# A change to a kernel

A Trainium2 kernel in raw Bass. Each change is traced through the code before it is run; then its result is given, and at the end why.

## The inputs

From the reference program:

~~~python
D_MODEL = 2048
BATCH = 1
SEQ = 256
DEPTH = 1
PLE_DIM = 256
MIX_WIDTH = D_MODEL
HG_KEY = 128
HG_VAL = 128
HG_WIDTH = MIX_WIDTH // 2
HG_HEADS = HG_WIDTH // HG_KEY
ATT_HEAD_DIM = 128
ATT_WIDTH = MIX_WIDTH - HG_WIDTH
ATT_HEADS = ATT_WIDTH // ATT_HEAD_DIM
DILATED_BRANCHES = ((128, 1), (512, 4), (2048, 16))
ATT_BLOCK = 128
CHUNK = 64
D_FF = 5632
CONV_WIDTH = 3
EPS = 1e-6
IN_SIZES = (HG_WIDTH, HG_WIDTH, HG_WIDTH, HG_WIDTH, ATT_WIDTH, ATT_WIDTH, ATT_WIDTH)
IN_COLS = sum(IN_SIZES)
MEM_LEN = 256
HEAD_DIM = 128
N_CONV_GROUPS = 4
CONV_W = N_CONV_GROUPS * HEAD_DIM
CONV_K = 31
N_FOX_HEADS = 8
FOX_W = N_FOX_HEADS * HEAD_DIM
N_MEM_HEADS = 4
MEM_W = N_MEM_HEADS * HEAD_DIM
MIX_W = CONV_W + FOX_W + MEM_W
Q_BLOCK = 128
FORGET_BIAS_INIT = 2.0
D_IN = 3 * CONV_W + 4 * FOX_W + N_FOX_HEADS + 2 * MEM_W
_drawn_inputs = setup_inputs
def setup_inputs(seed=0):
    out = dict(first_inputs(seed))
    for name, value in second_inputs(seed + 1).items():
        if name != "x":
            out[name + "_2"] = value
    return out
def setup_inputs(seed=0):
    import zlib
    import numpy as np
    out = dict(_drawn_inputs(seed))
    spreads = {}
    factors = {'conv_b': 3.489,
     'mem_2': 3.391,
     'norm_g_2': 4.972,
     'mem_norm_g_2': 8.0,
     'b_f_2': 64.0,
     'conv_b_2': 39.043,
     'conv_ln_g_2': 42.152,
     'conv_ln_b_2': 171.871,
     'w_mem_kv_2': 3.228}
    for name, (base, spread) in spreads.items():
        noise = np.random.default_rng([zlib.crc32(name.encode()), seed]).standard_normal(out[name].shape)
        drawn = base * np.exp(spread * noise) if base else spread * noise
        out[name] = __import__('jax').numpy.asarray(drawn.astype(out[name].dtype))
    for name, factor in factors.items():
        out[name] = (out[name] * factor).astype(out[name].dtype)
    return out
~~~

## The kernel

This version passes the check below. Parts that the changes do not touch are left out, as marked.

~~~python
from contextlib import ExitStack
import numpy as np
import concourse.bass as bass
from concourse import mybir
F32 = mybir.dt.float32
F32R = mybir.dt.float32r
BF16 = mybir.dt.bfloat16
U8 = mybir.dt.uint8
ALU = mybir.AluOpType
ACT = mybir.ActivationFunctionType
AX_X = mybir.AxisListType.X
P = 128
T = 256
D = 2048
KT = D // P
HEADS = 8
MEM_HEADS = 4
GROUPS = 4
# ... lines 19 to 23 left out
NS = 4
# ... lines 25 to 28 left out
FOX_ROWS = 2 * PARTS * HEADS
QUARTERS = 4
# ... lines 31 to 35 left out
G_UP, U_UP = 80, 80
G_DOWN, U_DOWN = 168, 168
G_PE = 232
G_PG, U_PG = 234, 184
# ... lines 40 to 57 left out
class Chain:
    def __init__(self, eng, sem):
        self.eng, self.sem, self.base, self.j = eng, sem, 0, 0
    def link(self, ins):
        self.j += 1
        ins.then_inc(self.sem, 1)
        self.eng.wait_ge(self.sem, self.base + self.j)
    def enter(self, i, per):
        self.start, self.per = self.base + self.j, per
        self.base, self.j = self.start + i * per, 0
    def leave(self, n):
        assert self.j == self.per, f"{self.sem}: {self.j} steps in the loop's body, {self.per} stated"
        self.base, self.j = self.start + n * self.per, 0
def build(nc, a, out):
    with ExitStack() as ctx:
        def sem(name):
            return ctx.enter_context(nc.semaphore(name))
# ... lines 75 to 80 left out
        def over(name, region_at, offset, shape, dt=F32):
            return nc.alloc_sbuf_tensor_at(name, shape, dt, offset=region_at + offset)
# ... lines 83 to 98 left out
        rstd = sb("rstd", [P, T])
        acc = sb("acc", [P, T])
# ... lines 101 to 104 left out
        mult = sb("mult", [P, 3 * P], BF16)
# ... lines 106 to 110 left out
        a_at = at[0]
# ... lines 112 to 114 left out
        KB = 1024
# ... lines 116 to 155 left out
        var = work0("var", [P, T])
        sm = work0("sm", [P, 3 * P])
        pT = work0("pT", [P, 3 * P])
        mixed = over("mixed", big_at, 64 * KB, [P, KT, T])
        sq1 = over("sq1", big_at, 80 * KB, [P, T])
        mem_again = over("mem_again", big_at, 48 * KB, [P, KT, T])
        first_up = over("first_up", big_at, 82 * KB, [P, 2, T])
# ... lines 163 to 168 stand in the diff
        pg_x = over("pg_x", big_at, 48 * KB, [P, 2, T])
        pg_s = over("pg_s", big_at, 50 * KB, [P, 2, T])
        xs_y = big[:, 0:KT, :]
        xs_cv = big[:, 40:44, :]
        w2 = [32 * KB]
        def work2(name, shape):
            t = over(name, big_at, w2[0], shape)
            w2[0] += (int(np.prod(shape[1:])) * 4 + 31) // 32 * 32
            assert w2[0] <= 80 * KB
# ... lines 178 to 206 left out
        sq3 = sq4[:, 0, :]
        h4 = over("h4", a_at, 0, [P, KT, T])
        o_out = over("o_out", a_at, 16 * KB, [P, KT, T])
        assert at[0] <= nc.sbuf_top, at[0] - nc.sbuf_top
        ps = ctx.enter_context(nc.psum_tensor("ps", [P, 2, 2 * T], F32))
        ps_lev = ctx.enter_context(nc.psum_tensor("ps_lev", [P, 2, 2, T], F32))
        ps_sc = ctx.enter_context(nc.psum_tensor("ps_sc", [P, 2 * T], F32))
        ps_t = ctx.enter_context(nc.psum_tensor("ps_t", [P, 2 * T], F32))
        bank_a = ctx.enter_context(nc.psum_tensor("bank_a", [P, 2 * T], F32))
        ps_a, ps_cross = bank_a[:, 0:T], bank_a[:, T:T + P]
# ... lines 217 to 223 stand in the diff
                S[name] = sem(name)
            return S[name]
        once = {name: (kind, n + 1) for kind, names in (
            ("summed", ("x_summed", "mixed_summed", "h1_summed", "mem_summed", "y_summed", "h3_summed", "uc_summed",
                        "usq_summed", "h4_summed")),
# ... lines 229 to 237 stand in the diff
            return s(kind), n
# ... lines 239 to 246 stand in the diff
        def step(name, n):
            kind, before = steps[name]
            return s(kind), n + before
        w_landed = [sem(f"w_landed{i}") for i in range(NS)]
        w_hi, w_lo, w_used = sem("w_hi"), sem("w_lo"), sem("w_used")
        part_made, small_ready, out_free = sem("part_made"), sem("small_ready"), sem("out_free")
        vector_step, scalar_step, pool_step = sem("vector_step"), sem("scalar_step"), sem("pool_step")
# ... lines 254 to 256 left out
        def output_made(eng, g, o, last, before):
            eng.wait_ge(*((w_used, g + 1) if o == last else (part_made, before + o + 1)))
        block = ctx.enter_context(nc.Block())
# ... lines 260 to 268 left out
        def quarter(c):
            return slice(c * KT // QUARTERS, (c + 1) * KT // QUARTERS)
        def column(name, i, n=1):
            return vec[:, bass.ds(V[name] + i, n)]
        @block.sync
        def _(sp):
            def load(g, source, slot):
                if not (isinstance(g, int) and g < NS):
                    sp.wait_ge(w_used, g - (NS - 1))
# ... lines 278 to 286 left out
            def constant(dst, name, done="consts_in"):
                full = tuple(slice(None) for _ in dst.shape)
                sp.dma_start(dst[full], a[name]).then_inc(s(done), 16)
# ... lines 290 to 318 left out
            sp.wait_ge(w_used, G_DOWN)
# ... lines 320 to 327 left out
            for c in range(QUARTERS):
                sp.wait_ge(*(s("o_ready"), c + 1) if c < QUARTERS - 1 else (s("o_last"), 1))
                sp.dma_start(out[:, quarter(c), :], o_out[:, quarter(c), :]).then_inc(s("out_done"), 16)
            sp.wait_ge(s("out_done"), QUARTERS * 16)
        @block.scalar
        def _(act):
            chain = Chain(act, scalar_step)
            link = chain.link
            def hi(start, i, per, j, cells=KT):
                slot = (start + j) % NS
                act.wait_ge(w_landed[slot], i * (16 * per // NS) + 16 * ((start + j) // NS + 1))
                act.activation(whi[:, slot, 0:cells * P], stage[:, slot, 0:cells * P], ACT.Copy).then_inc(w_hi, 1)
            def evac(u, b, ahead=0):
                act.wait_ge(w_used, u + ahead + 1)
                act.wait_ge(out_free, u + 1)
                act.activation(small[:, b, :], ps[:, b, T:2 * T], ACT.Copy).then_inc(small_ready, 1)
            def inverse_root(t, waits, done):
                act.wait_ge(*waits)
                link(act.activation(t, t, ACT.Ln))
                act.activation(t, t, ACT.Exp, scale=-0.5).then_inc(done, 1)
            def norm(t, name):
                inverse_root(t, event(name + "_ms"), event(name + "_norm")[0])
            def split_hi(dst, src, done, scale=1.0):
                act.activation(dst, src, ACT.Copy, scale=scale).then_inc(step(done, 0)[0] if done in steps else s(done), 1)
            for c in range(QUARTERS):
                act.dma_start(x_in[:, x_part(c)], a["xT"][:, x_part(c)]).then_inc(s(f"x_in{c}"), 16)
            act.wait_ge(out_free, 2)
            act.activation(dummy[:, 1:2], dummy[:, 0:1], ACT.Copy).then_inc(small_ready, 2)
            for c in range(QUARTERS):
                act.wait_ge(s(f"x_in{c}"), 16)
                act.activation(squares[:, quarter(c), :], h[:, quarter(c), :], ACT.Square).then_inc(step("x_squared", 0)[0], 1)
                act.wait_ge(s("xg"), (c + 1) * KT // QUARTERS)
                act.activation(act_a[:, quarter(c), 0:T], xg[:, quarter(c), :], ACT.Copy).then_inc(s("xs_x_hi"), 1)
            act.wait_ge(w_landed[2], 16)
            act.activation(whi[:, 2, :], stage[:, 2, :], ACT.Copy).then_inc(w_hi, 3)
# ... lines 363 to 373 left out
            def attention_out(n):
                wait(act, "att_out", n + 1)
                act.activation(xs_mix[:, bass.ds(HEADS + n, 1), 0:T], ps_b.unsqueeze(1), ACT.Copy).then_inc(s("att_hi"), 1)
            def recurrence_out(n):
                wait(act, "o_done", n + 1)
                act.activation(xs_mix[:, bass.ds(n, 1), 0:T], osb[:, :].unsqueeze(1), ACT.Copy).then_inc(s("o_hi"), 1)
            def sigmoid(e, x, lin, done, i):
                wait(act, lin, i + 1)
                act.activation(e[:, :], x[:, :], ACT.Sigmoid).then_inc(s(done), 1)
            def turned(dst, ready, done, i):
                wait(act, ready, i + 1)
                act.activation(dst[:, :, :], ps_t[:, 0:T].rearrange("p (a b) -> p a b", a=2), ACT.Copy).then_inc(s(done), 1)
# ... lines 386 to 389 left out
            def cross(i):
                wait(act, "lev_ready", i * 5 + 5)
                act.activation(sT[:, P:2 * P], ps_cross, ACT.Copy).then_inc(s("cross_ready"), 1)
            def recurrence_squared(i):
                wait(act, "hg_out", i + 1)
                act.activation(osq[:, :], ps_a, ACT.Square).then_inc(s("osq_ready"), 1)
# ... lines 396 to 491 left out
            recurrence_out(HEADS - 1)
            for j in range(4):
                evac(U_OUT + j, (j + 1) % 2)
                hi(G_OUT, 0, 0, j + 3)
            with act.Fori(0, 3) as i:
                for j in range(4):
                    evac(U_OUT + 4 + 4 * i + j, (j + 1) % 2)
# ... lines 499 to 505 stand in the diff
                act.activation(mixed[:, quarter(c), :], h[:, quarter(c), :], ACT.Square).then_inc(step("h1_sq", 0)[0], 1)
            evac(U_FILL, 1)
            hi(G_FILL, 0, 0, 3)
            split_h1(0)
            square_h1(0)
            evac(U_FILL + 1, 0)
# ... lines 512 to 520 left out
            def first_tap(block, b):
                w = [vec[:, bass.ds(V["conv"] + 4 * block + c, 1)] for c in (2, 3)]
# ... lines 523 to 525 left out
            def split_gated(pair):
                act.wait_ge(s("gv_done"), pair + 1)
                act.activation(big[:, bass.ds(pair, 1), 0:T], cy[:, 1:2, :], ACT.Copy).then_inc(s("xs_g_hi"), 1)
            def mlp_pairs(i, first=False, last=False):
                for q in range(2):
                    u = U_UP + 4 * i + 2 * q
                    pair = 2 * i + q
                    if first and not q:
                        hi(G_UP, 0, 4, 3)
                        for n, bank in enumerate(wide_banks):
                            act.wait_ge(w_used, u + n + 1)
                            act.wait_ge(out_free, u + n + 1)
                            act.activation(small[:, n, :], bank[:, T:2 * T], ACT.Copy).then_inc(small_ready, 1)
# ... lines 539 to 549 left out
                    else:
                        evac(u, 0)
                        hi(G_UP, i, 4, 2 * q + 3, DOWN_CELLS if last and q else KT)
                        split_gated(pair - 1)
                        first_tap(2 * pair, 0)
                        evac(u + 1, 1)
                        hi(G_UP, i, 4, 2 * q + 4, DOWN_CELLS if last else KT)
                    first_tap(2 * pair + 1, 1)
                    act.wait_ge(s("gate_conv"), pair + 1)
# ... lines 559 to 562 left out
            mlp_pairs(FT // 2 - 1, last=True)
            split_gated(FT - 1)
            norm(acc[:, :], "mem")
            def down_pair(i, last=False):
                for j in range(8):
                    if j % 4 == 3:
                        act.wait_ge(w_used, G_DOWN + 8 * i + j + 1)
                        act.wait_ge(out_free, U_DOWN + 2 * i + j // 4 + 1)
# ... lines 571 to 576 stand in the diff
            act.wait_ge(s("p_in"), 16)
            for k in range(2):
                split_hi(xs_p[:, k, 0:T], p_raw[:, k, :], "xs_p_hi")
            down_pair(KT // 2 - 1, last=True)
# ... lines 581 to 600 stand in the diff
            def split_h3(k):
                act.wait_ge(s("h3_ready"), k + 1)
                act.activation(act_a[:, bass.ds(k, 1), 0:T], h[:, bass.ds(k, 1), :], ACT.Copy,
                               scale=column("norm_g_2", k)).then_inc(s("xs_n_hi"), 1)
            def gate_blocks(i, first=False):
                for j in range(4):
                    k = 4 * i + j
                    evac(U_PG + k, j % 2, G_PG - U_PG)
                    hi(G_PG, i, 4, j + 3)
                    act.wait_ge(out_free, U_PG + k + 3)
# ... lines 611 to 632 left out
            act.activation(z1[:, :], z1[:, :], ACT.Exp, scale=-1.0).then_inc(event("z_exp")[0], 1)
            act.wait_ge(*event("z_exp"))
            act.activation(z1[:, :], z1[:, :], ACT.Ln, bias=1.0).then_inc(event("z_ln")[0], 1)
            def fox_turned(n):
                wait(act, "fp_turned", n + 1)
                act.activation(fpT[:, 0:3 * P], ps_t[:, 0:3 * P], ACT.Copy).then_inc(s("fpT_ready"), 1)
            def fox_out(n):
                wait(act, "fo_done", n + 1)
                act.activation(xs_y[:, bass.ds(GROUPS + n, 1), 0:T], fo[:, :].unsqueeze(1), ACT.Copy).then_inc(s("fo_hi"), 1)
            def tap_column(tap, k):
                return vec[:, bass.ds(V["taps"] + k * TAPS + tap, 1)]
            def first_taps():
                act.wait_ge(s("u_ready"), GROUPS)
                for k in range(GROUPS):
                    act.activation(uc[:, k, :], upad[:, k, 0:T], ACT.Identity, scale=tap_column(0, k),
                                   bias=column("conv_b_2", k)).then_inc(s("product_made"), 1)
# ... lines 649 to 655 left out
            def fox_head(i, before=None):
# ... lines 657 to 682 left out
                act.activation(fvtok[:, :, :], ps_b.rearrange("p (a b) -> p a b", a=2), ACT.Copy).then_inc(s("fvtok_ready"), 1)
# ... lines 684 to 691 left out
            def memory_turned(n):
                act.wait_ge(s("mp_turned"), n + 1)
                act.activation(fpT[:, :], ps_t[:, :], ACT.Copy).then_inc(s("mpT_ready"), 1)
            def memory_out(n):
                act.wait_ge(s("mo_done"), n + 1)
                act.activation(xs_y[:, GROUPS + HEADS + n, 0:T], fo[:, :], ACT.Copy).then_inc(s("mo_hi"), 1)
            for n in range(MEM_HEADS):
# ... lines 699 to 714 left out
                act.activation(fvtok[:, :, :], ps_b.rearrange("p (a b) -> p a b", a=2), ACT.Copy).then_inc(s("mvtok_ready"), 1)
            act.wait_ge(s("cl_ready"), GROUPS)
            act.activation(usq[:, :, :], uc[:, :, :], ACT.Tanh, scale=0.5).then_inc(event("cl_sig")[0], 1)
            for k in range(GROUPS):
# ... lines 719 to 722 left out
                if k == 0:
                    act.wait_ge(*event("cs_ready"))
                    act.activation(xs_cv[:, :, 0:T], uc[:, :, :], ACT.Copy).then_inc(s("xs_cv_hi"), 1)
# ... lines 726 to 745 left out
        def _(dve):
# ... lines 747 to 758 left out
            def scaled(u, b, dst, done, by=None, factor=None):
# ... lines 760 to 872 left out
            def first_head():
                u = U_MIX
                dve.tensor_tensor(hfx[:, :], first_outputs[0], rstd[:, :], ALU.mult).then_inc(s("hf_lin"), 1)
                dve.tensor_tensor(hqx[:, :], first_outputs[1], rstd[:, :], ALU.mult).then_inc(s("hq_lin"), 1)
# ... lines 877 to 990 left out
            for j in range(4):
                add(U_OUT + j, (j + 1) % 2, dst=mixed[:, j, :])
                lo(G_OUT, 0, 0, j + 3)
            with dve.Fori(0, 3) as i:
                for j in range(4):
                    add(U_OUT + 4 + 4 * i + j, (j + 1) % 2, dst=mixed[:, bass.ds(4 + 4 * i + j, 1), :].squeeze(1))
                    lo(G_OUT + 4, i, 4, j + 3)
            dve.wait_ge(*event("mixed_summed"))
            mean_square(ps_a, rstd[:, :], "mixed_ms")
# ... lines 1000 to 1013 stand in the diff
                    dve.scalar_tensor_tensor(out=act_a[:, k, T:2 * T], in0=h[:, k, :], scalar=column("ln_ffn_pre", k),
                                             in1=act_a[:, k, 0:T].bitcast(F32), op0=ALU.mult, op1=ALU.subtract)\
                       .then_inc(s("xs_u"), 1)
            dve.wait_ge(s("x_back"), QUARTERS * 16)
            h1_made(0)
            split_h1(0)
            add(U_FILL, 1, dst=mkv[:, 0, :])
            lo(G_FILL, 0, 0, 3)
            h1_made(1)
# ... lines 1023 to 1025 left out
            h1_made(2)
            h1_made(3)
# ... lines 1028 to 1032 left out
            def conv(block, b, done):
# ... lines 1034 to 1037 left out
                dve.scalar_tensor_tensor(out=cy[:, b, :], in0=upb[:, b, 0:T], scalar=w[0], in1=cy[:, b, :],
                                         op0=ALU.mult, op1=ALU.add).then_inc(s(done), 1)
            def gate(pair):
                conv(2 * pair + 1, 1, "val_conv")
                dve.wait_ge(s("gelu_done"), pair + 1)
                dve.wait_ge(s("val_conv"), pair + 1)
                dve.tensor_tensor(cy[:, 1, :], cy[:, 1, :], gl[:, :], ALU.mult).then_inc(s("gv_done"), 1)
            def split_gated(pair):
                dve.wait_ge(s("xs_g_hi"), pair + 1)
                dve.tensor_tensor(big[:, bass.ds(pair, 1), T:2 * T], cy[:, 1:2, :],
                                  big[:, bass.ds(pair, 1), 0:T].bitcast(F32), ALU.subtract).then_inc(s("xs_g"), 1)
            def mlp_pairs(i, first=False, last=False):
                for q in range(2):
                    u = U_UP + 4 * i + 2 * q
                    pair = 2 * i + q
                    if first and not q:
                        for n, bank in enumerate(wide_banks):
                            dve.wait_ge(small_ready, u + n + 1)
                            dve.tensor_tensor(first_up[:, n, :], bank[:, 0:T], small[:, n, :], ALU.add).then_inc(out_free, 1)
# ... lines 1057 to 1087 left out
            def down_pair(i, last=False):
                for j in range(8):
                    if j % 4 == 3:
                        add(U_DOWN + 2 * i + j // 4, j // 4, dst=y[:, bass.ds(2 * i + j // 4, 1), :].squeeze(1))
                    if not (last and j >= 6):
                        lo(G_DOWN, i, 8, j + 3, KT if last and j + 3 >= 8 else DOWN_CELLS)
# ... lines 1094 to 1099 left out
            down_pair(KT // 2 - 1, last=True)
            def split_h2(c):
                dve.wait_ge(s("xs_h_hi"), c + 1)
                dve.tensor_tensor(xs_h[:, quarter(c), T:2 * T], h[:, quarter(c), :],
                                  xs_h[:, quarter(c), 0:T].bitcast(F32), ALU.subtract).then_inc(s("xs_h"), 1)
            lo(G_PE, 0, 0, 1)
            dve.wait_ge(*event("y_summed"))
            mean_square(ps_a, rstd[:, :], "y_ms")
# ... lines 1108 to 1121 stand in the diff
            def gated(k, b):
                dve.wait_ge(s("pg_sig"), k + 1)
                link(dve.tensor_tensor(pg_s[:, b:b + 1, :], pg_s[:, b:b + 1, :], pe_out[:, bass.ds(k, 1), :], ALU.mult))
                dve.tensor_tensor(h[:, bass.ds(k, 1), :], h[:, bass.ds(k, 1), :], pg_s[:, b:b + 1, :], ALU.add)\
                   .then_inc(s("h3_ready"), 1)
            def split_h3(k):
                dve.wait_ge(s("xs_n_hi"), k + 1)
                dve.scalar_tensor_tensor(out=act_a[:, bass.ds(k, 1), T:2 * T], in0=h[:, bass.ds(k, 1), :],
                                         scalar=column("norm_g_2", k), in1=act_a[:, bass.ds(k, 1), 0:T].bitcast(F32),
                                         op0=ALU.mult, op1=ALU.subtract).then_inc(s("xs_n"), 1)
            def gate_blocks(i, first=False):
                for j in range(4):
                    k = 4 * i + j
                    add(U_PG + k, j % 2, dst=pg_x[:, j % 2, :])
                    if j or not first:
                        gated(k - 1, (j - 1) % 2)
                    lo(G_PG, i, 4, j + 3)
# ... lines 1139 to 1149 left out
            for n in range(GROUPS):
                u = U_CONV + 2 * n
                add(u, 0)
                if n == 0:
# ... lines 1154 to 1158 left out
                    dve.tensor_tensor(wfg[:, :, :], wfg[:, :, :],
                                      column("norm_g_2", 0, KT).unsqueeze(2).to_broadcast([P, KT, FOX_ROWS]), ALU.mult).then_inc(event("wfg_ready")[0], 1)
# ... lines 1161 to 1180 left out
            def forget_gate():
                dve.wait_ge(*event("z_ln"))
# ... lines 1183 to 1196 left out
            def fox_split(n):
                wait(dve, "fo_hi", n + 1)
                dve.tensor_tensor(xs_y[:, bass.ds(GROUPS + n, 1), T:2 * T], fo[:, :].unsqueeze(1),
                                  xs_y[:, bass.ds(GROUPS + n, 1), 0:T].bitcast(F32), ALU.subtract).then_inc(s("fo_split"), 1)
# ... lines 1201 to 1283 left out
            dve.wait_ge(*event("cl_sig"))
# ... lines 1285 to 1311 left out
            def out2(i, j, ahead):
# ... lines 1313 to 1316 left out
                dve.wait_ge(out_free, u + 3)
# ... lines 1318 to 1328 left out
            dve.wait_ge(*step("h4_gain", KT - 1))
            for c in range(QUARTERS - 1):
                dve.tensor_tensor(o_out[:, quarter(c), :], h4[:, quarter(c), :], by_norm, ALU.mult).then_inc(s("o_ready"), 1)
        @block.gpsimd
        def _(pool):
            chain = Chain(pool, pool_step)
            link = chain.link
            def halve(t, n, dst, done):
# ... lines 1337 to 1339 left out
                pool.tensor_tensor(dst, t[:, 0, :], t[:, 1, :], ALU.add).then_inc(event(done)[0], 1)
            pool.wait_ge(s("xs_x"), QUARTERS)
            for c in range(1, QUARTERS):
                pool.wait_ge(*step("x_squared", c + 1))
                link(pool.tensor_tensor(squares[:, quarter(0), :], squares[:, quarter(0), :], squares[:, quarter(c), :], ALU.add))
            halve(squares, KT // QUARTERS, acc[:, :], "x_sum")
            def decays(i):
# ... lines 1347 to 1349 left out
                for L in range(LEVELS):
# ... lines 1351 to 1362 left out
                    if L < LEVELS - 1:
                        pool.wait_ge(s("lev_in_ready"), i * LEVELS + L + 1)
                        link(pool.tensor_tensor(s0, s0, p1[:, :, m - 1:m].to_broadcast(shape), ALU.mult))
                        link(pool.tensor_tensor(p1, p1, p0[:, :, m - 1:m].to_broadcast(shape), ALU.mult))
# ... lines 1367 to 1371 left out
            def squares_and_gain(count, tile, sq, ready, done, gain):
                link(pool.memset(acc[:, :], 0.0))
                total = acc[:, :].unsqueeze(1)
                with pool.Fori(0, count) as i:
                    chain.enter(i, 1)
                    ready(i)
                    link(pool.tensor_tensor(sq, tile(i), tile(i), ALU.mult))
                    pool.tensor_tensor(total, total, sq, ALU.add).then_inc(step(done + "_acc", 0)[0], 1)
                    if gain is not None:
                        g = column(gain, i).unsqueeze(2).to_broadcast([P, 1, T])
                        pool.tensor_tensor(tile(i), tile(i), g, ALU.mult).then_inc(step(done + "_gain", 0)[0], 1)
                    pool.wait_ge(*step(done + "_acc", i + 1))
# ... lines 1384 to 1399 stand in the diff
                link(pool.tensor_tensor(mixed[:, quarter(0), :], mixed[:, quarter(0), :], mixed[:, quarter(c), :], ALU.add))
            halve(mixed, KT // QUARTERS, acc[:, :], "h1_sum")
            pool.wait_ge(*event("h1_norm"))
            def token_norm(i, first=False):
                for q in range(4):
                    n = 4 * i + q
                    pool.wait_ge(out_free, U_UP + n + 3)
                    wait(pool, "gate_conv" if q % 2 == 0 else "val_conv", 2 * i + q // 2)
                    src = first_up[:, q, :] if first and q < 2 else tmp[:, q % 2, :]
                    pool.tensor_tensor(upb[:, q % 2, 2:T + 2], src, rstd[:, :], ALU.mult).then_inc(s("up_ready"), 1)
            def memory_square(k):
                tile = mem_again[:, bass.ds(k, 1), :]
                link(pool.tensor_tensor(sq1[:, :].unsqueeze(1), tile, tile, ALU.mult))
                link(pool.tensor_tensor(acc[:, :], acc[:, :], sq1[:, :], ALU.add))
            token_norm(0, first=True)
            pool.wait_ge(s("mem_back"), 16)
            link(pool.memset(acc[:, :], 0.0))
# ... lines 1417 to 1419 left out
                memory_square(2 * n)
                memory_square(2 * n + 1)
                chain.leave(KT // 2)
            pool.memset(dummy[:, 0:1], 0.0).then_inc(event("mem_sum")[0], 1)
            with pool.Fori(0, FT // 2 - 1 - KT // 2) as n:
                token_norm(n + 1 + KT // 2)
            pool.wait_ge(*event("mem_norm"))
# ... lines 1427 to 1436 stand in the diff
                made = (sg_c, usq)[j % 2]
                for half in range(2):
                    pair = slice(2 * half, 2 * half + 2)
                    pool.wait_ge(s("product_made"), i * 16 + 4 * j + 2 * half + 2)
                    if not (isinstance(i, int) and j == 1):
                        pool.wait_ge(s("product_added"), i * 8 + 2 * (j - 1) + half - 1)
                    pool.tensor_tensor(uc[:, pair, :], uc[:, pair, :], made[:, pair, :], ALU.add).then_inc(s("product_added"), 1)
# ... lines 1444 to 1457 left out
            pool.wait_ge(*event("h4_last_sq"))
            link(pool.tensor_tensor(h4[:, KT - 1, :], h4[:, KT - 1, :],
                                    column("final_g", KT - 1).to_broadcast([P, T]), ALU.mult))
            pool.wait_ge(*step("h4_gain", KT - 1))
            pool.wait_ge(*event("h4_norm"))
            by_norm = rstd[:, :].unsqueeze(1).to_broadcast([P, KT // QUARTERS, T])
            last = quarter(QUARTERS - 1)
            pool.tensor_tensor(o_out[:, last, :], h4[:, last, :], by_norm, ALU.mult).then_inc(s("o_last"), 1)
        @block.tensor
        def _(pe):
# ... lines 1468 to 1472 left out
            def cells(slot, bank, xs, order, opens=True, closes=True, ready=None):
                for n, c in enumerate(order):
                    if ready is not None:
                        ready(c)
                    ins = product(slot, c, xs[:, c, :], bank, opens and n == 0, closes and n == len(order) - 1)
                return ins
            def await_block(start, i, per, j, u):
                pe.wait_ge(w_lo, i * per + (start + j + 1))
                pe.wait_ge(out_free, u + 1)
            def whole(start, i, per, j, u, bank, xs, order=tuple(range(KT)), ready=None):
                await_block(start, i, per, j, u)
                cells((start + j) % NS, bank, xs, order, ready=ready).then_inc(w_used, 1)
            def column_sums(dst, srcs, waits, done):
                for n, src in enumerate(srcs):
                    pe.wait_ge(*waits(n))
                    ins = pe.matmul(dst, ones[:, :], src, start=n == 0, stop=n == len(srcs) - 1)
                ins.then_inc(event(done)[0], 1)
            def turn(dst, src, done, inc=1):
                ins = pe.transpose(dst, src, ident[:, :])
                if inc:
                    ins.then_inc(s(done), 1)
            def masked_scores(q, k, terms):
                for t, (c0, c1) in enumerate(((0, P), (P, 3 * P))):
# ... lines 1496 to 1498 left out
                    ins = pe.matmul(ps_sc[:, c0:c1], q[:, rows], k[:, 0:n], start=not terms(rows, n), stop=True)
# ... lines 1500 to 1503 left out
            def recurrence_summed(n):
                wait(pe, "osq_ready", n + 1)
                wait(pe, "lev_used", (n + 1) * LEVELS)
                pe.matmul(ps_lev[:, 1, 0, :], ones[:, :], osq[:, :], start=True, stop=True).then_inc(s("o_summed"), 1)
# ... lines 1508 to 1512 left out
            def attention_out(n):
                wait(pe, "pT_ready", n + 1)
                weighted(ps_b, avtok, pT).then_inc(s("att_out"), 1)
            def levels(i, which):
                for n in which:
# ... lines 1518 to 1522 left out
                    if n < LEVELS:
                        width = P if n == 0 else P // 2
                        for c in range(2):
                            tile = slice(c * P, c * P + P)
                            ins = pe.matmul(ps_lev[:, n // 2 % 2, n % 2, c * width:(c + 1) * width], keys[:, tile],
                                            queries[:, tile] if n == 0 else odd(queries[:, tile], 2 ** (n - 1)),
                                            start=True, stop=True)
                    else:
                        ins = pe.matmul(ps_cross, keys[:, 0:P], queries[:, P:T], start=True, stop=True)
                    if n % 2 or n == LEVELS:
                        ins.then_inc(s("lev_ready"), 1)
# ... lines 1534 to 1552 left out
            def recurrence_weighted(i):
                wait(pe, "lev_used", (i + 1) * LEVELS)
                wait(pe, "cross_ready", i + 1)
                weighted(ps_a, vtok, sT).then_inc(s("hg_out"), 1)
            def last_block(start, i, u, b):
                await_block(start, i, 8, 6, u + 6)
# ... lines 1559 to 1561 left out
            def first_head():
# ... lines 1563 to 1566 left out
                for c in range(QUARTERS):
                    for g, dst in enumerate(first_outputs):
                        pe.wait_ge(*first_landed(g, c))
                        for k in range(KT)[quarter(c)]:
                            if g == 0:
                                pe.wait_ge(s("xg"), k + 1)
                            ins = pe.matmul(dst, stage[:, g, k * P:(k + 1) * P], xg[:, k, :], start=k == 0, stop=k == KT - 1)
                        if c == QUARTERS - 1:
                            ins.then_inc(w_used, 1)
                pe.wait_ge(w_lo, 3)
                cells(2, 0, act_a, range(KT),
                      ready=lambda c: pe.wait_ge(s("xs_x"), c * QUARTERS // KT + 1)).then_inc(w_used, 1)
                await_block(G_MIX, 0, 8, 3, u + 3)
# ... lines 1580 to 1582 left out
                cells(3, 1, act_a, range(KT // 2, KT), opens=False).then_inc(w_used, 1)
# ... lines 1584 to 1642 left out
            await_block(G_OUT, 0, 0, 0, U_OUT)
# ... lines 1644 to 1646 left out
            await_block(G_OUT, 0, 0, 1, U_OUT + 1)
# ... lines 1648 to 1652 left out
            for j in range(2):
                cells((G_OUT + j) % NS, (j + 1) % 2, xs_mix, late, opens=False).then_inc(w_used, 1)
# ... lines 1655 to 1659 left out
            await_block(G_FILL, 0, 0, 0, U_FILL)
            cells(G_FILL % NS, 1, xs_mem, range(KT // 2), closes=False)
            column_sums(ps_a, [acc[:, :]], lambda n: step("mixed_acc", KT), "mixed_summed")
            cells(G_FILL % NS, 1, xs_mem, range(KT // 2, KT), opens=False).then_inc(w_used, 1)
            whole(G_FILL, 0, 0, 1, U_FILL + 1, 0, xs_mem)
            whole(G_FILL, 0, 0, 2, U_FILL + 2, 1, xs_mem)
            for c in range(QUARTERS):
                for j, bank in enumerate(wide_banks):
                    if c == 0:
                        pe.wait_ge(w_lo, G_UP + j + 1)
                    ins = cells((G_UP + j) % NS, bank, act_a, range(KT)[quarter(c)], opens=c == 0, closes=c == QUARTERS - 1,
                                ready=None if j else lambda c: pe.wait_ge(s("xs_u"), c + 1))
                    if c == QUARTERS - 1:
                        ins.then_inc(w_used, 1)
            pe.wait_ge(w_lo, G_UP + 3)
            pe.wait_ge(out_free, U_FILL + 4)
            cells((G_UP + 2) % NS, 0, act_a, range(KT)).then_inc(w_used, 1)
            pe.wait_ge(w_lo, G_UP + 4)
            pe.wait_ge(out_free, U_FILL + 5)
            cells((G_UP + 3) % NS, 1, act_a, range(3 * KT // 4), closes=False)
            column_sums(ps_b, [acc[:, :]], lambda n: event("h1_sum"), "h1_summed")
            cells((G_UP + 3) % NS, 1, act_a, range(3 * KT // 4, KT), opens=False).then_inc(w_used, 1)
            with pe.Fori(0, FT // 2 - 1) as i:
                for j in range(4):
                    whole(G_UP + 4, i, 4, j, U_UP + 4 + 4 * i + j, j % 2, act_a)
            column_sums(ps_sc[:, 0:T], [acc[:, :]], lambda n: event("mem_sum"), "mem_summed")
            with pe.Fori(0, KT // 2) as i:
                for j in range(8):
                    part, bank = j % 4, j // 4
                    pe.wait_ge(w_lo, G_DOWN + 8 * i + j + 1)
                    if part == 0:
                        pe.wait_ge(out_free, U_DOWN + 2 * i + bank + 1)
                    if j < 4:
                        pe.wait_ge(s("xs_g"), DOWN_CELLS * (part + 1))
                    for c in range(DOWN_CELLS):
                        k = DOWN_CELLS * part + c
                        ins = product((G_DOWN + j) % NS, c, big[:, k, :], bank, k == 0, k == FT - 1)
                    ins.then_inc(w_used, 1)
            def parts(g, outs, last, per, xs, kept=None):
                pe.wait_ge(w_lo, g + 1)
                for o in outs:
                    if kept is not None and kept + o >= len(whole_outputs):
                        pe.wait_ge(s("pe_kept"), kept + o - len(whole_outputs) + 1)
                    place = whole_outputs[o % len(whole_outputs)]
                    for c in range(per):
                        cell = slice((o * per + c) * P, (o * per + c + 1) * P)
                        x_hi, x_lo = xs[:, c, 0:T], xs[:, c, T:2 * T]
                        pe.matmul(place, whi[:, g % NS, cell], x_hi, start=c == 0, stop=False)
                        pe.matmul(place, whi[:, g % NS, cell], x_lo, start=False, stop=False)
                        ins = pe.matmul(place, wlo[:, g % NS, cell], x_hi, start=False, stop=c == per - 1)
# ... lines 1710 to 1721 stand in the diff
            late = KT - 2
            for j in range(2):
                await_block(G_CONV, 0, 0, j, U_CONV + j)
                cells((G_CONV + j) % NS, j, act_a, range(late), closes=False,
                      ready=None if j else lambda c: pe.wait_ge(s("xs_n"), c + 1))
            for j in range(2):
                cells((G_CONV + j) % NS, j, act_a, range(late, KT), opens=False,
                      ready=None if j else lambda c: pe.wait_ge(s("xs_n"), c + 1)).then_inc(w_used, 1)
            column_sums(ps_b, [acc[:, :]], lambda n: step("h3_acc", KT), "h3_summed")
            for j in range(2, 2 * GROUPS):
                whole(G_CONV, 0, 0, j, U_CONV + j, j % 2, act_a)
            pe.wait_ge(*event("wfg_ready"))
            for k in range(KT):
                ins = pe.matmul(ps_t[0:FOX_ROWS, 0:T], wfg[:, k, :], h[:, k, :], start=k == 0, stop=k == KT - 1)
            ins.then_inc(s("fl_ready"), 1)
# ... lines 1737 to 1740 left out
            def fox_out(n):
                wait(pe, "fvtok_ready", n + 1)
                wait(pe, "fpT_ready", n + 1)
                weighted(ps_a, fvtok, fpT).then_inc(s("fo_ready"), 1)
# ... lines 1745 to 1772 left out
            def memory_out(n):
# ... lines 1774 to 1777 left out
                pe.matmul(ps_a, fvtok[:, 1, :], fpT[:, T:2 * T], start=False, stop=True).then_inc(s("mo_ready"), 1)
            pe.wait_ge(s("mkv_ready"), HEADS)
            for n in range(MEM_HEADS):
# ... lines 1781 to 1785 left out
                else:
                    await_block(G_MEM, 0, 0, 1, u + 1)
                    cells((G_MEM + 1) % NS, 1, act_a, range(KT // 2), closes=False)
                    fox_turned(HEADS - 1)
                    cells((G_MEM + 1) % NS, 1, act_a, range(KT // 2, KT), opens=False).then_inc(w_used, 1)
                memory_out(n - 1) if n else fox_out(HEADS - 1)
                pe.wait_ge(s("mq_ready"), n + 1)
                for t in range(2):
                    ins = pe.matmul(ps_sc[:, t * T:t * T + T], fqT[:, t * P:t * P + P], mkv[:, n, :], start=True, stop=True)
                ins.then_inc(s("msc_ready"), 1)
# ... lines 1796 to 1812 left out
            with pe.Fori(0, 4) as i:
                for j in range(4):
                    whole(G_OUT2, i, 4, j, U_OUT2 + 4 * i + j, j % 2, xs_y, order,
                          ready=None if j else lambda c: c == 0 and pe.wait_ge(s("xs_yc"), GROUPS))
# ... lines 1817 to 1894 left out
~~~

## The check

Each version is built for the chip and then run in the instruction-level simulator with its race detector on. The run must end, and the outputs must be finite and agree with the reference within bounds. A version can fail by a data race, a semaphore race, a deadlock, NaN or inf, wrong values, a read of memory that it has not written, or a refusal by the build. The simulator fills memory that was never written with NaN and refuses most reads of bytes that still belong to an earlier tile.

## Change 1, to the kernel above

~~~diff
--- before.py
+++ after.py
@@ -163,6 +163,7 @@
         y = over("y", a_at, 0, [P, KT, T])
         p_raw = over("p_raw", a_at, 20 * KB, [P, 2, T])
         sq2 = over("sq2", a_at, 22 * KB, [P, T])
+        y_sq = over("y_sq", a_at, 23 * KB, [P, T])
         xs_p = act_a[:, 8:10, :]
         xs_h = big[:, 0:KT, :]
         pe_out = over("pe_out", big_at, 32 * KB, [P, KT, T])
@@ -217,7 +218,8 @@
         ps_b = ctx.enter_context(nc.psum_tensor("ps_b", [P, 2 * T], F32))[:, 0:T]
         wide_banks = [ps_lev[:, b, :, :].rearrange("p a b -> p (a b)") for b in range(2)]
         first_outputs = [ps_lev[:, 0, 0, :], ps_lev[:, 1, 0, :]]
-        whole_outputs = [ps_lev[:, 0, 0, :], ps_lev[:, 1, 0, :], ps_sc[:, 0:T], ps_t[:, 0:T]]
+        whole_outputs = [ps_lev[:, 0, 0, :], ps_lev[:, 1, 0, :], ps_sc[:, 0:T], ps_t[:, 0:T],
+                         ps_lev[:, 0, 1, :], ps_lev[:, 1, 1, :], ps_sc[:, T:2 * T], ps_t[:, T:2 * T]]
         S = {}
         def s(name):
             if name not in S:
@@ -229,9 +231,8 @@
             ("mean_square", ("x_ms", "mixed_ms", "h1_ms", "mem_ms", "y_ms", "h3_ms", "uc_ms", "h4_ms")),
             ("normed", ("x_norm", "mixed_norm", "h1_norm", "mem_norm", "y_norm", "h3_norm", "uc_norm", "h4_norm")),
             ("squares_added", ("x_sum", "h1_sum", "mem_sum", "uc_sum", "usq_sum")),
-            ("first_added", ("h2_first",)),
             ("vector_made", ("wfg_ready", "z_abs", "usq_ready", "cs_ready")),
-            ("scalar_made", ("z_exp", "z_ln", "cl_sig", "h4_last_sq")),
+            ("scalar_made", ("y_last_sq", "z_exp", "z_ln", "cl_sig", "h4_last_sq")),
         ) for n, name in enumerate(names)}
         def event(name):
             kind, n = once[name]
@@ -239,8 +240,7 @@
         steps = {name: (kind, n * count) for kind, count, names in (
             ("square_added", KT, ("mixed_acc", "y_acc", "h3_acc", "h4_acc")),
             ("gain_put", KT, ("mixed_gain", "y_gain", "h4_gain")),
-            ("norm_put", QUARTERS - 1, ("y_scaled",)),
-            ("residual_put", QUARTERS - 1, ("h2_ready",)),
+            ("residual_made", QUARTERS, ("h1_made", "h2_made")),
             ("tile_high", KT, ("xs_mem_hi", "xs_u_hi")),
             ("quarter_squared", QUARTERS, ("x_squared", "h1_sq")),
         ) for n, name in enumerate(names)}
@@ -499,7 +499,7 @@
                     hi(G_OUT + 4, i, 4, j + 3)
             norm(rstd[:, :], "mixed")
             def split_h1(c):
-                act.wait_ge(s("h1_made"), c + 1)
+                act.wait_ge(*step("h1_made", c + 1))
                 for k in range(KT)[quarter(c)]:
                     split_hi(act_a[:, k, 0:T], h[:, k, :], "xs_u_hi", column("ln_ffn_pre", k))
             def square_h1(c):
@@ -571,6 +571,8 @@
                         act.activation(small[:, j // 4, :], ps[:, j // 4, T:2 * T], ACT.Copy).then_inc(small_ready, 1)
                     if last and j == 7:
                         act.activation(dummy[:, 1:2], ones[:, 0:1], ACT.Ln)
+                        act.wait_ge(out_free, U_DOWN + KT + 2)
+                        act.activation(y_sq[:, :], y[:, KT - 1, :], ACT.Square).then_inc(event("y_last_sq")[0], 1)
                     hi(G_DOWN, i, 8, j + 3, KT if last and j + 3 >= 8 else DOWN_CELLS)
             with act.Fori(0, KT // 2 - 1) as i:
                 down_pair(i)
@@ -581,20 +583,19 @@
             def keep(outputs):
                 for o in outputs:
                     output_made(act, G_PE + o // 8, o % 8, 7, o // 8 * 7)
-                    act.activation(pe_out[:, o, :], whole_outputs[o % 4], ACT.Copy).then_inc(s("pe_kept"), 1)
+                    act.activation(pe_out[:, o, :], whole_outputs[o % len(whole_outputs)], ACT.Copy).then_inc(s("pe_kept"), 1)
             def split_h2(c):
-                act.wait_ge(*step("h2_ready", c) if c else event("h2_first"))
+                act.wait_ge(*step("h2_made", c + 1))
                 act.activation(xs_h[:, quarter(c), 0:T], h[:, quarter(c), :], ACT.Copy).then_inc(s("xs_h_hi"), 1)
-            keep(range(3))
             norm(rstd[:, :], "y")
-            keep(range(3, 7))
+            keep(range(6))
+            split_h2(0)
             hi(G_PE, 0, 0, 3)
-            keep(range(7, 11))
-            split_h2(0)
-            keep(range(11, 13))
+            keep(range(6, 8))
             split_h2(1)
-            keep(range(13, 16))
+            keep(range(8, 12))
             split_h2(2)
+            keep(range(12, 16))
             split_h2(3)
             hi(G_PE, 0, 0, 4)
             act.activation(dummy[:, 0:1], rstd[:, 0:1], ACT.Sigmoid)
@@ -1000,14 +1001,13 @@
             dve.wait_ge(*step("mixed_gain", KT))
             dve.wait_ge(*event("mixed_norm"))
             by_norm = rstd[:, :].unsqueeze(1).to_broadcast([P, KT // QUARTERS, T])
-            def normed(t, c, name):
-                dve.tensor_tensor(t[:, quarter(c), :], t[:, quarter(c), :], by_norm, ALU.mult).then_inc(step(name, 0)[0], 1)
+            def scaled_by_norm(t, c):
+                link(dve.tensor_tensor(t[:, quarter(c), :], t[:, quarter(c), :], by_norm, ALU.mult))
+            def residual(t, c, name):
+                dve.tensor_tensor(h[:, quarter(c), :], h[:, quarter(c), :], t[:, quarter(c), :], ALU.add).then_inc(step(name, 0)[0], 1)
             def h1_made(c):
-                link(dve.tensor_tensor(mixed[:, quarter(c), :], mixed[:, quarter(c), :], by_norm, ALU.mult))
-                dve.tensor_tensor(h[:, quarter(c), :], h[:, quarter(c), :], mixed[:, quarter(c), :], ALU.add).then_inc(s("h1_made"), 1)
-            def add_first(t, scaled, done):
-                dve.wait_ge(*step(scaled, 1))
-                dve.tensor_tensor(h[:, quarter(0), :], h[:, quarter(0), :], t[:, quarter(0), :], ALU.add).then_inc(event(done)[0], 1)
+                scaled_by_norm(mixed, c)
+                residual(mixed, c, "h1_made")
             def split_h1(c):
                 for k in range(KT)[quarter(c)]:
                     dve.wait_ge(*step("xs_u_hi", k + 1))
@@ -1108,14 +1108,18 @@
             lo(G_PE, 0, 0, 2)
             dve.wait_ge(*step("y_gain", KT))
             dve.wait_ge(*event("y_norm"))
-            normed(y, 0, "y_scaled")
-            normed(y, 1, "y_scaled")
-            add_first(y, "y_scaled", "h2_first")
-            normed(y, 2, "y_scaled")
+            scaled_by_norm(y, 0)
+            residual(y, 0, "h2_made")
+            scaled_by_norm(y, 1)
             split_h2(0)
+            residual(y, 1, "h2_made")
             lo(G_PE, 0, 0, 3)
             split_h2(1)
+            scaled_by_norm(y, 2)
+            residual(y, 2, "h2_made")
+            scaled_by_norm(y, 3)
             split_h2(2)
+            residual(y, 3, "h2_made")
             split_h2(3)
             lo(G_PE, 0, 0, 4)
             dve.wait_ge(s("pe_kept"), KT)
@@ -1384,16 +1388,6 @@
                     chain.leave(count)
             squares_and_gain(KT, lambda i: mixed[:, bass.ds(i, 1), :], sq1[:, :].unsqueeze(1),
                              lambda i: pool.wait_ge(out_free, U_OUT + i + 3), "mixed", "ln_mix_post")
-            def residual(t, name):
-                by_norm = rstd[:, :].unsqueeze(1).to_broadcast([P, KT // QUARTERS, T])
-                last = quarter(QUARTERS - 1)
-                pool.wait_ge(*step(name + "_gain", KT))
-                link(pool.tensor_tensor(t[:, last, :], t[:, last, :], by_norm, ALU.mult))
-                for c in range(1, QUARTERS):
-                    if c < QUARTERS - 1:
-                        pool.wait_ge(*step(name + "_scaled", c + 1))
-                    pool.tensor_tensor(h[:, quarter(c), :], h[:, quarter(c), :], t[:, quarter(c), :], ALU.add)\
-                        .then_inc(step("h2_ready", 0)[0], 1)
             pool.wait_ge(s("xs_u"), KT)
             for c in range(1, QUARTERS):
                 pool.wait_ge(*step("h1_sq", c + 1))
@@ -1427,10 +1421,12 @@
             for k in range(HEADS):
                 pool.tensor_tensor(mkv[:, k, :], mkv[:, k, :], acc[:, :], ALU.mult).then_inc(s("mkv_ready"), 1)
             pool.wait_ge(s("mkv_ready"), HEADS)
-            squares_and_gain(KT, lambda i: y[:, bass.ds(i, 1), :], sq2[:, :].unsqueeze(1),
+            squares_and_gain(KT - 1, lambda i: y[:, bass.ds(i, 1), :], sq2[:, :].unsqueeze(1),
                              lambda i: pool.wait_ge(out_free, U_DOWN + i + 3), "y", "ln_ffn_post")
+            pool.wait_ge(*event("y_last_sq"))
+            pool.tensor_tensor(y[:, KT - 1, :], y[:, KT - 1, :], column("ln_ffn_post", KT - 1).to_broadcast([P, T]),
+                               ALU.mult).then_inc(step("y_gain", 0)[0], 1)
             pool.wait_ge(*event("y_norm"))
-            residual(y, "y")
             squares_and_gain(KT, lambda i: h[:, bass.ds(i, 1), :], sq3.unsqueeze(1),
                              lambda i: pool.wait_ge(s("h3_ready"), i + 1), "h3", None)
             def add_tap(i, j):
@@ -1710,12 +1706,20 @@
                     ins.then_inc(w_used if o == last else part_made, 1)
             pe.wait_ge(s("xs_p"), 2)
             parts(G_PE, range(4), 7, 2, xs_p, 0)
-            column_sums(ps_a, [acc[:, :]], lambda n: step("y_acc", KT), "y_summed")
+            column_sums(ps_a, [acc[:, :], y_sq[:, :]],
+                        lambda n: event("y_last_sq") if n else step("y_acc", KT - 1), "y_summed")
             parts(G_PE, range(4, 8), 7, 2, xs_p, 0)
             parts(G_PE + 1, range(8), 7, 2, xs_p, 8)
-            for j in range(4):
-                whole(G_PG, 0, 0, j, U_PG + j, j % 2, xs_h,
-                      ready=None if j else lambda c: pe.wait_ge(s("xs_h"), c * QUARTERS // KT + 1))
+            for c in range(QUARTERS):
+                for j in range(2):
+                    if c == 0:
+                        await_block(G_PG, 0, 0, j, U_PG + j)
+                    ins = cells((G_PG + j) % NS, j, xs_h, range(KT)[quarter(c)], opens=c == 0, closes=c == QUARTERS - 1,
+                                ready=None if j else lambda c: pe.wait_ge(s("xs_h"), c * QUARTERS // KT + 1))
+                    if c == QUARTERS - 1:
+                        ins.then_inc(w_used, 1)
+            for j in range(2, 4):
+                whole(G_PG, 0, 0, j, U_PG + j, j % 2, xs_h)
             with pe.Fori(0, 3) as i:
                 for j in range(4):
                     whole(G_PG + 4, i, 4, j, U_PG + 4 + 4 * i + j, j % 2, xs_h)
~~~

### Trace

1. The hunks, in order.
- `y_sq` is added at `a_at` + 23 KiB, [P, T] fp32, 1 KiB.
- `whole_outputs` grows from 4 to 8 places: the upper halves of the two `ps_lev` banks, of `ps_sc` and of `ps_t`.
- `once`: `h2_first` goes and `y_last_sq` enters at the head of `scalar_made`.
- `steps`: `norm_put` and `residual_put` go; `residual_made` (4 each for `h1_made`, `h2_made`) enters.
- ScalarE: `split_h1` waits through `step`; the last `down_pair` squares `y[:, KT-1]`; the `keep`/`split_h2` order is new.
- VectorE: `scaled_by_norm` and `residual` make all quarters of h1 and h2.
- GpSimd: `residual` is gone; `squares_and_gain` for y has count KT - 1, plus one loose gain.
- TensorE: the y column sum takes two sources; the first two PG blocks are interleaved by quarter.

2. Space and neighbours of `y_sq`. `y` is 0 to 16 KiB, `xs_p = act_a[:, 8:10, :]` is 16 to 20 KiB (2 KiB per tile), `p_raw` 20 to 22, `sq2` 22 to 23, so `y_sq` is 23 to 24 KiB, inside `act_a` tile 11. The up matmuls that read this tile finish before the last down pair, whose ScalarE wait is on `w_used`. The next visible writer is `split_h3(11)`, long after `norm(rstd, "y")`, which waits `y_ms`, which follows `y_summed`. No clash shows; the left-out region names cannot be judged.

3. Does ScalarE read `y[:, 15]` after it is written? It waits `out_free >= U_DOWN + KT + 2` = 168 + 18 = 186. GpSimd's own wait for tile i is `U_DOWN + i + 3`, which for i = 15 is also 186. VectorE's `add` for tile 15 needs only the `small_ready` increment printed just above the new lines. The wait can be met, with no cycle. GpSimd's gain overwrites tile 15 only after `y_last_sq`, so read before write holds.

4. `scalar_made` counts. `y_last_sq` is 1, `z_exp` 2, `z_ln` 3, `cl_sig` 4, `h4_last_sq` 5. The issue order is the same, one increment each. `residual_made`: h1 reaches 4, and h2's step c + 1 waits 5 + c. VectorE makes four of each. These agree.

5. ScalarE against VectorE in the h2 stretch. `split_h2(0)` waits 5, from `residual(y, 0)`. VectorE's `split_h2(0)` waits `xs_h_hi` 1, then makes residual 1 (count 6). `lo(G_PE, 0, 0, 3)` needs the `hi` that ScalarE issues after its `split_h2(0)`. ScalarE's `split_h2(1)` needs 6, already made before that `lo`. Residual 2 (7) follows VectorE's `split_h2(1)`, and residual 3 (8) follows its `split_h2(2)`. ScalarE asks in the same order, so there is no cycle.
 `keep(range(6))` needs outputs 0 to 5, for which TensorE waits on no `pe_kept`; outputs 8 to 15 wait 1 to 8, and `keep` reaches those.
 PG blocks 0 and 1 need `w_lo` up to 236, the `lo` at offset 3; block 2 needs offset 4, which comes after `split_h2(3)` and depends on no PG product. Closed.

6. Interleaved PG groups. j = 0 uses `ps` bank 0 and j = 1 bank 1. Each opens at c == 0 and closes at c == 3, in separate banks, so neither clears the other's written-bits. `w_used` is incremented j = 0 then j = 1. Good.

7. Eight `whole_outputs` in four banks. Each group closes before the next opens in its bank, so the bit clearing loses nothing. Another question: may TensorE write a bank that ScalarE reads? Output 4 goes to `ps_lev[:, 0, 1, :]` with no `pe_kept` wait, while ScalarE's `keep` of output 0 reads `ps_lev[:, 0, 0, :]` after `part_made >= 1`. Output 8 waits `pe_kept >= 1` and may be in flight while output 4 is read from the same bank. The bytes are disjoint, yet the Trainium skill's PSUM page says two engines on one bank and quadrant collide even on disjoint columns. By order alone this is open. Whether it overlaps depends on timing: output 4 starts right after the column sum, while ScalarE first waits for `mean_square`, Ln and Exp. A possible fault, not a certain one.

8. The `square_added` counter. `steps` holds `("square_added", KT, ("mixed_acc", "y_acc", "h3_acc", "h4_acc"))` with base `n * count`: mixed 0, y 16, h3 32, h4 48. This line is unchanged. In `squares_and_gain` each trip increments once, through `.then_inc(step(done + "_acc", 0)[0], 1)`, and then waits `step(done + "_acc", i + 1)`.
 - mixed: count 16, counter 16.
 - y: count is now 15. The first trip leaves 17 and waits 17; a middle trip i = 7 leaves 24 and waits 24; the last, i = 14, leaves 31 and waits 31.
 - The column sum waits `step("y_acc", KT - 1)` = 31, which is met.

9. Does anything supply the 16th y increment? The loose gain increments `step("y_gain", 0)[0]`, which is `gain_put`: it ends at 32, as VectorE's `step("y_gain", KT)` needs. ScalarE's Square increments `scalar_made`. Neither touches `square_added`, which stays at 31.

10. The h3 loop. `squares_and_gain(KT, ..., "h3", None)`, i = 0: `ready` waits `h3_ready >= 1`, the square is linked, and the add into `acc` raises `square_added` to 32. Then `pool.wait_ge(*step("h3_acc", 1))` asks for 33. Only a later trip of this same loop would raise it, and GpSimd is the engine waiting. Could an unseen line add one? In the version before, the counter had to be 32 at the loop's start for these waits to mean their own trip, so a spare increment is not indicated, and the loop body is printed whole. The other tracked loop, h4, is last in its list, so its short count would hurt no later base; y stands in the middle.

11. What follows from the stop. TensorE's `column_sums(ps_b, [acc], lambda n: step("h3_acc", KT), "h3_summed")` waits 48 and never gets it. `h3_ms` and `h3_norm` then cannot come, so the run cannot end. The chain's `pool_step` bookkeeping is consistent (`enter(i, 1)`, `leave(count)`), so no build assertion steps in.

12. Weighing. The stuck wait of 33 against 32 is met on every schedule. The shared banks of step 7 come earlier in time but have disjoint bytes and depend on overlap, so they rank second. The forecast is a hang in GpSimd's first h3 trip, with a bank conflict as the main alternative.

Verdict before the run: it deadlocks (chance of passing: 3 in 100).

### Result

The version failed with a data race.

~~~text
PsumBankConflict: PSUM bank conflict (core 0): Activation READ(ps_lev) and the earlier PE WRITE(ps_lev) both use PSUM bank 2, partitions 0-31, and nothing orders them: the earlier instruction is PE instruction #7058 and engine Activation is only synchronized with PE instructions through #7052.
Prior Instruction I-6994 :  PE Matmult out=[dt.float32@ps_lev_set+256:[[1024, 128], [1, 256]]] in=[dt.float32r@act_a_70_set+4608:[[8192, 128], [1, 256]], dt.float32r@wlo_50_set+1152:[[8192, 128], [1, 128]]] start_tensor_calc=False stop_tensor_calc=True tile_size=(128, 128) tile_position=(0, 0)  update:S[part_made]++1
Current Instruction I-1316 : ACT Activation wait:S[part_made]>=1 out=[dt.float32@pe_out_109_set:[[4096, 128], [1, 256]]] in=[dt.float32@ps_lev_set:[[1024, 128], [1, 256]], 0, 1, 0] func=ActivationFunctionType.Copy  update:S[pe_kept]++1
~~~

## Trying a fix

Step 7: ScalarE's copy of output 0 and #7058, TensorE's write of output 4 at `ps_lev_set+256`, share bank 2. `whole_outputs` must again hold one place per bank. Steps 8 to 10 also hold: `y_acc` supplies 15 where `h3_acc` assumes 16, so `y_acc` needs its own counter.

~~~diff
--- before.py
+++ after.py
@@ -219,6 +219,5 @@
         wide_banks = [ps_lev[:, b, :, :].rearrange("p a b -> p (a b)") for b in range(2)]
         first_outputs = [ps_lev[:, 0, 0, :], ps_lev[:, 1, 0, :]]
-        whole_outputs = [ps_lev[:, 0, 0, :], ps_lev[:, 1, 0, :], ps_sc[:, 0:T], ps_t[:, 0:T],
-                         ps_lev[:, 0, 1, :], ps_lev[:, 1, 1, :], ps_sc[:, T:2 * T], ps_t[:, T:2 * T]]
+        whole_outputs = [ps_lev[:, 0, 0, :], ps_lev[:, 1, 0, :], ps_sc[:, 0:T], ps_t[:, 0:T]]
         S = {}
         def s(name):
@@ -239,5 +238,6 @@
             return s(kind), n
         steps = {name: (kind, n * count) for kind, count, names in (
-            ("square_added", KT, ("mixed_acc", "y_acc", "h3_acc", "h4_acc")),
+            ("square_added", KT, ("mixed_acc", "h3_acc", "h4_acc")),
+            ("y_square_added", KT - 1, ("y_acc",)),
             ("gain_put", KT, ("mixed_gain", "y_gain", "h4_gain")),
             ("residual_made", QUARTERS, ("h1_made", "h2_made")),
~~~

With four places, `pe_kept >= o - 3` orders each reuse of a bank after its copy, and `keep` reaches outputs in order, so no cycle appears. The y squares count 1 to 15 on their own semaphore; `h3_acc` starts at 16 and `h4_acc` at 32. The new semaphore is offset by the kinds that the change removed. What remains is a left-out region over `y_sq`, or a left-out line that relies on the old counts; both seem unlikely. Chance of passing: 87 in 100.

The patched version passed the check.

The run confirms that the two hunks together pass; it proves neither alone, and the patched version was not run on a chip. The patch cures the fault: output 4 again waits for `pe_kept` 1. It gives up the four added places, so TensorE makes each of outputs 4 to 7 only after `keep` has copied the output four before it. One place per bank is not the only cure, so the "must" before the patch is too strict: with eight places, a wait in `parts` that starts at `kept + o >= 4` and asks for `pe_kept >= kept + o - 3` would give the same order.

## Why change 1 failed

The deciding rule is in the message and on the Trainium skill's PSUM page: different engines must be ordered per bank and quadrant, even on disjoint columns. Before the change, `whole_outputs` had four places in four banks, so the wait in `parts`, `kept + o >= len(whole_outputs)`, held each reuse of a bank until its last output was copied.

The PSUM page says such an overlap on a chip raises an error and corrupts reads. Whether these two overlap depends on timing (not run).

The trace in hindsight. Step 7 found the exact pair, outputs 0 and 4, and the right rule, then called it "A possible fault, not a certain one". It judged by when output 4 would run. A detector of missing order does not need the accesses to coincide: the `keep` wait covers only `part_made` 1, the wait for `y_ms` in `norm` reaches only the y column sum, which TensorE issues before output 4, and step 5 had already noted that outputs 0 to 5 have no `pe_kept` wait. The missing order is thus certain.

Step 12 repeated the error by ranking the race second because its bytes are disjoint, which step 7's own rule makes irrelevant. The race comes before any h3 work.

The hang of steps 8 to 10 recounts correctly: 31 after y, 32 after the first h3 add, against a wait for 33. The failing run stopped before it, so no run showed it. The patched version does not have it, since `y_acc` counts on a semaphore of its own and `h3_acc` starts from the 16 that `mixed_acc` supplies.

To carry over. When a change packs more matmul outputs into the halves of PSUM banks already in use, check that every write to a bank is ordered against every other engine's access to the same bank and quadrant. Treat a missing order as a certain race for the checker, whatever the likely timing.
